# A change to a kernel

A Trainium2 kernel in Tile for eight cores. Each change is traced through the code before it is run; then its result is given, and at the end why.

## The inputs

From the reference program:

~~~python
D_MODEL = 1024
BATCH = 1
SEQ = 256
DEPTH = 2
N_HYB = (DEPTH + 1) // 2
N_REC = DEPTH // 2
NORM_EPS = 1e-6
CONV_K = 4
D_FF = 2816
D_SSM = D_MODEL
SSM_HEAD_DIM = 64
SSM_HEADS = D_SSM // SSM_HEAD_DIM
SSM_GROUPS = 2
SSM_STATE = 128
SSM_CONV_DIM = D_SSM + 2 * SSM_GROUPS * SSM_STATE
SSD_CHUNK = 128
FOX_HEAD_DIM = 128
FOX_HEADS = 8
D_FOX = FOX_HEADS * FOX_HEAD_DIM
Q_BLOCK = 128
HYB_IN = D_SSM + SSM_CONV_DIM + SSM_HEADS + 3 * D_FOX + FOX_HEADS
D_RNN = D_MODEL
RNN_BLOCKS = 8
RNN_BLOCK = D_RNN // RNN_BLOCKS
RG_LRU_C = 8.0
kernel_name = "hybrid_ssd_fox_rglru_macaron_sandwich"
~~~

The reference program's inputs, by name, type and shape, before any split over the cores:

~~~text
x: bfloat16 [1, 256, 1024]
norm_g: bfloat16 [2, 6, 1024]
ffn_w_in: bfloat16 [2, 2, 1024, 5632]
ffn_w_out: bfloat16 [2, 2, 2816, 1024]
hyb_w_in: bfloat16 [1, 1024, 5656]
ssm_conv_w: bfloat16 [1, 4, 1536]
ssm_conv_b: bfloat16 [1, 1536]
ssm_dt_bias: bfloat16 [1, 16]
ssm_a_log: bfloat16 [1, 16]
ssm_d: bfloat16 [1, 16]
ssm_norm_g: bfloat16 [1, 1024]
fox_b_f: bfloat16 [1, 8]
hyb_w_out: bfloat16 [1, 2048, 1024]
rec_w_in: bfloat16 [1, 1024, 2048]
rec_conv_w: bfloat16 [1, 4, 1024]
rec_conv_b: bfloat16 [1, 1024]
rec_w_a: bfloat16 [1, 8, 128, 128]
rec_b_a: bfloat16 [1, 1024]
rec_w_x: bfloat16 [1, 8, 128, 128]
rec_b_x: bfloat16 [1, 1024]
rec_lambda: bfloat16 [1, 1024]
rec_w_out: bfloat16 [1, 1024, 1024]
~~~

## The kernel

This version passes the check below. Parts that the changes do not touch are left out, as marked.

~~~python
import contextlib
import numpy as np
import concourse.bass as bass
from concourse import mybir
BF = mybir.dt.bfloat16
I32 = mybir.dt.int32
F32 = mybir.dt.float32
ALU = mybir.AluOpType
ACT = mybir.ActivationFunctionType
AX = mybir.AxisListType
ALL = ("core_a", "core_b", "hbm")
P = 128
NC = 8
NT = 128
TS = NT // NC
D = 1024
DC = 8
FF = 352
FP = 384
EPS = 1e-6
NEG = -1.0e30
def input_shard_spec():
# ... lines 23 to 38 left out
def kernel(tc, ins, outs):
# ... lines 40 to 74 left out
    ):
        def st(shape, dt, name):
            return S.tile(shape, dt, name=name)
# ... lines 78 to 80 left out
        def kt(shape, dt, name, bufs=None):
            return K.tile(shape, dt, name=name, tag=shared_tag.get(name, name), bufs=1 if name in one_buf and name not in shared_tag else bufs)
        def mm_t(dt=F32, n=512, tag="mm", bufs=3):
            return PS.tile([P, n], dt, name=tag, tag=tag, bufs=bufs)
# ... lines 85 to 98 left out
        ident = cbt[:, 0:128]
        ones = cbt[:, 128:256]
        maskU = cbt[:, 256:384]
        sel = cbt[:, 384:400]
        win = {}
        wout = {}
        for i in range(2):
            win[i] = W.tile([P, DC, 2, FP], BF, name=f"win{i}")
            nc.vector.memset(win[i][:, :, :, FF:FP], 0.0)
            wout[i] = W.tile([P, 3, D], BF, name=f"wout{i}")
            nc.vector.memset(wout[i][96:128, 2, :], 0.0)
        todo = []
        def queue_load(dst, src, first):
            todo.append((dst, src, first))
        def load_now(n):
            for _ in range(n):
                dst, src, _f = todo.pop(0)()
                nc.sync.dma_start(out=dst, in_=src)
        def load_after(gate, n):
            for _ in range(n):
                dst, src, first = todo.pop(0)()
                nc.gpsimd.tensor_copy(out=first, in_=gate)
                nc.sync.dma_start(out=dst, in_=src)
# ... lines 122 to 125 left out
            def lin(g):
                if g == 0:
                    if i > 1:
                        win[i] = win[i - 2]
                t = win[i]
                return t[:, :, g, 0:FF], src[:, :, bass.ds(pid_s * FF + g * 2816, FF)], t[0:1, 0, g, 0:1]
            def lout(k):
                if k == 0:
                    if i > 1:
                        wout[i] = wout[i - 2]
                o = wout[i]
                if k == 0:
                    return o[:, 0:2, :], wsrc[0:256, :].rearrange("(m p) f -> p m f", p=P), o[0:1, 0, 0:1]
                return o[0:96, 2, :], wsrc[256:352, :], o[0:1, 2, 0:1]
# ... lines 140 to 168 left out
        hwin = W.tile([P, DC, 7, P], BF, name="hwin")
        wdf = W.tile([P, DC, 3], BF, name="wdf")
        nc.sync.dma_start(out=wdf[:, :, 0:2], in_=hw[:, :, bass.ds(pid_s * 2 + 2560, 2)])
        nc.sync.dma_start(out=wdf[:, :, 2:3], in_=hw[:, :, bass.ds(pid_s + 5648, 1)])
        hwout = W.tile([P, 2, D], BF, name="hwout")
        def simple(dst, src, first):
            todo.append(lambda: (dst, src, first))
# ... lines 176 to 184 left out
        rwin = W.tile([P, DC, 2, P], BF, name="rwin")
# ... lines 186 to 188 left out
        rwa = W.tile([P, 2, P], BF, name="rwa")
        simple(rwa[:, 0, :], ins["rec_w_a"][0, 0], rwa[0:1, 0, 0:1])
        simple(rwa[:, 1, :], ins["rec_w_x"][0, 0], rwa[0:1, 1, 0:1])
        rwout = W.tile([P, D], BF, name="rwout")
# ... lines 193 to 200 left out
        NS = 6
        snd = [[st([P, D + 2 * s], BF, f"snd{s}_{h}") for h in range(2)] for s in range(2)]
        rcv = [[st([P, D + 2 if s == 1 else D], BF, f"rcv{s}_{h}") for h in range(2)] for s in range(NS)]
        rcvF = [st([P, D], BF, f"rcvF{h}") for h in range(2)]
        agr = [[st([P, NC, P], BF, f"agr{s}_{h}") for h in range(2)] for s in range(NS - 1)]
        fin = [st([P, D], BF, f"fin{h}") for h in range(2)]
        shared = [t[:] for r in rcv for t in r] + [t[:] for r in agr for t in r] + [t[:] for t in fin] + [t[:] for t in rcvF]
        with tc.collective(replica_groups=[list(range(8))], shared_outs=shared, sems=4 * NS + 2) as cc:
            sem_i = [0]
            def exch(dst, src, **pat):
                s = cc.sems[sem_i[0]]
                sem_i[0] += 1
                inc = cc.remote_dma_broadcast_einops(dst, src, remote_sem=s, **pat)
                cc.wait_inc(s, inc, acquire=[dst])
            epsc = st([P, 1], F32, "epsc")
            nc.vector.memset(epsc[:], EPS)
            coef = [st([P, 3, TS], F32, f"coef{h}") for h in range(2)]
            for h in range(2):
                nc.vector.memset(coef[h][:, 0, :], 1.0)
            phase = {"ld": None, "ops": []}
            def lut(**kw):
                with tc.issue_after(phase["ld"].ins) if phase["ld"] else contextlib.nullcontext():
                    phase["ops"].append(nc.scalar.activation(**kw))
            def new_phase(name):
                with contextlib.ExitStack() as stack:
                    for i in phase["ops"][-16:]:
                        stack.enter_context(tc.issue_after(i.ins))
                    phase["ld"] = nc.scalar.preload_act_table_set(name)
                phase["ops"] = []
            def newton_rsqrt(dst, v, y, t):
                hs_ = (slice(0, P // 2), slice(P // 2, P))
                nc.vector.tensor_scalar(out=y[:].bitcast(I32), in0=v[:].bitcast(I32), scalar1=-0.5, scalar2=1597463007.0, op0=ALU.mult, op1=ALU.add)
                for k in range(2):
                    for c in hs_:
                        nc.vector.tensor_tensor(out=t[:, c], in0=y[:, c], in1=v[:, c], op=ALU.mult)
                    for c in hs_:
                        nc.vector.scalar_tensor_tensor(out=t[:, c], in0=t[:, c], scalar=-0.5, in1=y[:, c], op0=ALU.mult, op1=ALU.mult)
                    for c in hs_:
                        nc.vector.scalar_tensor_tensor(out=(y if k == 0 else dst)[:, c], in0=t[:, c], scalar=1.5, in1=y[:, c], op0=ALU.add, op1=ALU.mult)
            def warm(gate, n, tag="y"):
                t = mm_t(tag=tag, bufs={"y": 2, "mm": 3}[tag])
                for _ in range(n):
                    nc.tensor.matmul(t[:], ones, gate, start=True, stop=True)
            gT = st([P, 12, DC], F32, "gT")
            def gain_setup():
                gps = PS.tile([P, 96], BF, name="gps", tag="ss", bufs=1)
                nc.tensor.transpose(gps[:], gst[:], ident[0:96, 0:96])
                nc.vector.tensor_copy(out=gT[:], in_=gps[:].rearrange("p (n c) -> p n c", c=DC))
            def gain_half():
                for l in range(2):
                    for j in (1, 5):
                        n = l * 6 + j
                        nc.vector.tensor_scalar(out=gT[:, n, :], in0=gT[:, n, :], scalar1=0.5, scalar2=None, op0=ALU.mult)
            def gb(l, j, n):
                return gT[:, l * 6 + j, :].unsqueeze(2).to_broadcast([P, DC, n])
            xn0 = []
            x0_exp = []
            x0_dr = []
            def x0_stat(h):
                junk = snd[0][h]
                ssum = kt([P, 1], F32, "ssum")
                if h == 0:
                    nc.scalar.activation(out=junk[:], in_=xtok[h][:], func=ACT.Square, accum_out=ssum[:])
                else:
                    nc.vector.scalar_tensor_tensor(out=junk[:], in0=xtok[h][:], scalar=1.0, in1=xtok[h][:], op0=ALU.mult, op1=ALU.mult, accum_out=ssum[:])
                r = kt([P, 1], F32, "r0")
                nc.scalar.activation(out=r[:], in_=ssum[:], func=ACT.Ln, scale=1.0 / D, bias=epsc[:])
                nc.scalar.activation(out=r[:], in_=r[:], func=ACT.Exp, scale=-0.5)
                dr = kt([P, P], BF, "dr")
                nc.vector.tensor_scalar(out=dr[:], in0=ident, scalar1=r[:], scalar2=None, op0=ALU.mult)
                x0_dr.append(dr)
            def x0_norm(h):
                dr = x0_dr[h]
                xt = st([P, DC, P], BF, f"xn0_{h}")
                xps = [mm_t(tag="y", bufs=2) for _ in range(2)] if h == 0 else [mm_t(tag=g, bufs=1) for g in ("yr", "ss2")]
                for c in range(DC):
                    nc.tensor.matmul(xps[c // 4][:, (c % 4) * P:(c % 4 + 1) * P], xtok[h][:, c * P:(c + 1) * P], dr[:], start=True, stop=True)
                nc.vector.tensor_tensor(out=xt[:, 0:4, :], in0=xps[0][:].rearrange("p (c t) -> p c t", c=4),
                                        in1=gT[:, 0, 0:4].unsqueeze(2).to_broadcast([P, 4, P]), op=ALU.mult)
                for c in (4, 5):
                    nc.scalar.activation(out=xt[:, c, :], in_=xps[1][:, (c - 4) * P:(c - 3) * P], func=ACT.Copy, scale=gT[:, 0, c:c + 1])
                nc.vector.tensor_tensor(out=xt[:, 6:8, :], in0=xps[1][:, 2 * P:4 * P].rearrange("p (c t) -> p c t", c=2),
                                        in1=gT[:, 0, 6:8].unsqueeze(2).to_broadcast([P, 2, P]), op=ALU.mult)
                xn0.append(xt)
            xres, stk = [None, None], [None, None]
            def carry(h, x):
                xres[h] = x
                k = kt([P, DC, 3, TS], BF, f"stk{h}")
                nc.scalar.activation(out=k[:, :, 0, :], in_=x[:], func=ACT.Square)
                stk[h] = k
            def own_setup():
                xop = PS.tile([P, DC, 2 * TS], BF, name="xop", tag="ss", bufs=1)
                for c in range(DC):
                    nc.tensor.transpose(xop[:, c, :], xown[:, c * P:(c + 1) * P], ident[0:2 * TS, 0:2 * TS])
                for h in range(2):
                    t = kt([P, DC, TS], F32, f"xres{h}", bufs=2)
                    nc.vector.tensor_copy(out=t[:], in_=xop[:, :, h * TS:(h + 1) * TS])
                    carry(h, t)
            def act_in(s, h):
                if s == 0:
                    return lambda c: xn0[h][:, c, :]
                t = agr[s - 1][h]
                return lambda c: t[:, :, c * TS:(c + 1) * TS]
            last_mm = [None]
            pin = []
            def send(s, h, ys, copy0=nc.vector.tensor_copy):
                o = snd[s % 2][h]
                e0 = copy0(out=o[:, 0:512], in_=ys[0][:])
                e1 = nc.scalar.copy(out=o[:, 512:1024], in_=ys[1][:])
                pin[:] = [last_mm[0], e0, e1]
                exch(rcv[s][h][:], o[:, 0:D], rearrange="R (S a) f -> S (R a) f")
                load_after(o[0:1, 0:1], release.get((s, "a", h), 0))
            def ffn_pre(s, i, h):
# ... lines 314 to 317 left out
                def gate(m):
                    ps = mm_t()
                    pss.append(ps)
                    for c in range(DC):
                        nc.tensor.matmul(ps[:, 0:P], w[:, c, 0, m * P:(m + 1) * P], xin(c), start=(c == 0), stop=(c == DC - 1))
                    gcs.append(kt([P, P], F32, "tm", bufs=3))
                    sgs.append(kt([P, P], F32, "th", bufs=3))
                    nc.vector.tensor_scalar(out=gcs[m][:], in0=ps[:, 0:P], scalar1=-43.0, scalar2=None, op0=ALU.max)
                def sig(m, k):
                    if k == 1:
                        lut(out=sgs[m][:], in_=sgs[m][:], func=ACT.Ln, bias=1.0)
                    else:
                        lut(out=sgs[m][:], in_=(sgs if k else gcs)[m][:], func=ACT.Exp, scale=-1.0)
                def silu(m):
                    gs = kt([P, P], F32, "h1", bufs=3)
                    nc.gpsimd.tensor_tensor(out=gs[:], in0=gcs[m][:], in1=sgs[m][:], op=ALU.mult)
                    gss.append(gs)
                def up(m):
                    for c in range(DC):
                        nc.tensor.matmul(pss[m][:, P:2 * P], w[:, c, 1, m * P:(m + 1) * P], xin(c), start=(c == 0), stop=(c == DC - 1))
                def glu(m):
                    nc.vector.tensor_tensor(out=hT[:, m, :], in0=gss[m][:], in1=pss[m][:, P:2 * P], op=ALU.mult)
                gate(0)
                yield
                sig(0, 0)
                gate(1)
                sig(0, 1)
                sig(1, 0)
                yield
                gate(2)
                sig(0, 2)
                silu(0)
                yield
                sig(1, 1)
                sig(2, 0)
                yield
                up(0)
                sig(1, 2)
                silu(1)
                sig(2, 1)
                yield
                glu(0)
                sig(2, 2)
                silu(2)
                yield
                up(1)
                glu(1)
                yield
                up(2)
                yield
                glu(2)
                yield
                ys = [mm_t(tag="y", bufs=2) for _ in range(2)]
                for m in range(3):
                    for n in range(2):
                        last_mm[0] = nc.tensor.matmul(ys[n][:], hT[:, m, :], wo[:, m, n * 512:(n + 1) * 512], start=(m == 0), stop=(m == 2))
                    if m < 2:
                        yield
                send(s, h, ys)
                yield
            xbs = [None, None]
            def post(s, h, gpost, gnext, gnn):
                rc = rcv[s][h]
                if s == 1:
                    pgn = PS.tile([P, 1], F32, name="pgn", tag="ss", bufs=1)
                    for k in range(2):
                        nc.tensor.matmul(pgn[:], gmask, rc[:, D + k:D + k + 1], start=(k == 0), stop=(k == 1))
                    rg = kt([P, 1], F32, "rgc")
                    lut(out=rg[:], in_=pgn[:], func=ACT.Ln, scale=1.0 / 512, bias=epsc[:])
                    lut(out=rg[:], in_=rg[:], func=ACT.Exp, scale=-0.5)
                    yield
                    selr = kt([P, TS], BF, "selr")
                    nc.vector.tensor_scalar(out=selr[:], in0=sel, scalar1=rg[:], scalar2=None, op0=ALU.mult)
                    yield
                yr = PS.tile([P, DC, TS], F32, name="yr", tag="yr", bufs=1)
                if s == 1:
                    for c in range(DC):
                        nc.tensor.matmul(yr[:, c, :], rcvF[h][:, c * P:(c + 1) * P], sel, start=True, stop=False)
                        nc.tensor.matmul(yr[:, c, :], rc[:, c * P:(c + 1) * P], selr[:], start=False, stop=True)
                else:
                    for c in range(DC):
                        nc.tensor.matmul(yr[:, c, :], rc[:, c * P:(c + 1) * P], sel, start=True, stop=True)
                sq = kt([P, DC, TS], BF, "sq")
                nc.scalar.activation(out=sq[:], in_=yr[:], func=ACT.Square)
                yg = kt([P, DC, TS], F32, "yg")
                nc.vector.tensor_tensor(out=yg[:], in0=yr[:], in1=gb(*gpost, TS), op=ALU.mult)
                last = gnext is None
                x = xres[h]
                if not last:
                    k = stk[h]
                    nc.gpsimd.tensor_tensor(out=k[:, :, 2, :], in0=yg[:], in1=yg[:], op=ALU.mult)
                yield
                s1 = PS.tile([P, TS], F32, name="s1", tag="ss", bufs=1)
                for c in range(DC):
                    nc.tensor.matmul(s1[:], ones, sq[:, c, :], start=(c == 0), stop=(c == DC - 1))
                cf_ = coef[h]
                ln1 = kt([P, TS], F32, "ln1")
                lut(out=ln1[:], in_=s1[:], func=ACT.Ln, scale=1.0 / D, bias=epsc[:])
                if not last:
                    nc.vector.scalar_tensor_tensor(out=k[:, :, 1, :], in0=yg[:], scalar=2.0, in1=x[:], op0=ALU.mult, op1=ALU.mult)
                yield
                lut(out=cf_[:, 1, :], in_=ln1[:], func=ACT.Exp, scale=-0.5)
                r1 = cf_[:, 1, :].unsqueeze(1).to_broadcast([P, DC, TS])
                if not last:
                    lut(out=cf_[:, 2, :], in_=ln1[:], func=ACT.Exp, scale=-1.0)
                t = kt([P, DC, TS], F32, "t2")
                nc.vector.tensor_tensor(out=t[:], in0=yg[:], in1=r1, op=ALU.mult)
                yield
                if last:
                    xn = kt([P, DC, TS], BF, "xfin")
                    nc.vector.tensor_tensor(out=xn[:], in0=t[:], in1=x[:], op=ALU.add)
                    tps = [PS.tile([TS, 512], BF, name="tp", tag=g, bufs=1) for g in ("yr", "ss2")]
                    for c in range(DC):
                        nc.tensor.transpose(tps[c // 4][:, (c % 4) * P:(c % 4 + 1) * P], xn[:, c, :], ident)
                    ob = snd[0][h][0:TS, :]
                    nc.vector.tensor_copy(out=ob[:, 0:512], in_=tps[0][:])
                    nc.scalar.copy(out=ob[:, 512:1024], in_=tps[1][:])
                    exch(fin[h][:], ob, repeat="R a f -> S (R a) f")
                    nc.sync.dma_start(out=out[0, h * P:(h + 1) * P, :], in_=fin[h][:])
                    yield
                    return
                s2 = PS.tile([P, 3, TS], F32, name="s2", tag="ss2", bufs=1)
                for c in range(DC):
                    nc.tensor.matmul(s2[:].rearrange("p k t -> p (k t)"), ones, k[:, c, :, :].rearrange("p k t -> p (k t)"), start=(c == 0), stop=(c == DC - 1))
                q = kt([P, 3, TS], F32, "q")
                nc.vector.tensor_tensor(out=q[:], in0=s2[:], in1=cf_[:], op=ALU.mult)
                yield
                v2 = kt([P, TS], F32, "v2")
                nc.vector.tensor_reduce(out=v2[:], in_=q[:].rearrange("p k t -> p t k"), axis=AX.X, op=ALU.add)
                xn = kt([P, DC, TS], F32, f"xres{h}", bufs=2)
                nc.vector.tensor_tensor(out=xn[:], in0=t[:], in1=x[:], op=ALU.add)
                r2 = kt([P, TS], F32, "r2")
                lut(out=r2[:], in_=v2[:], func=ACT.Ln, scale=1.0 / D, bias=epsc[:])
                yield
                t1 = kt([P, DC, TS], F32, "t1")
                nc.vector.tensor_tensor(out=t1[:], in0=xn[:], in1=gb(*gnext, TS), op=ALU.mult)
                yield
                lut(out=r2[:], in_=r2[:], func=ACT.Exp, scale=-0.5)
                xb = kt([P, DC, TS], BF, "xb")
                nc.vector.tensor_tensor(out=xb[:], in0=t1[:], in1=r2[:].unsqueeze(1).to_broadcast([P, DC, TS]), op=ALU.mult)
                exch(agr[s][h][:], xb[:].rearrange("p c t -> p (c t)"), repeat="R p f -> S p R f")
                load_after(xb[0:1, 0, 0:1], release.get((s, "g", h), 0))
                yield
                if gnn is not None:
                    carry(h, xn)
                else:
                    xres[h] = xn
                yield
            Xp = acol = b3 = cbuf = dcol = dgr = dgs = pT = ph = pps = rbuf = cl5 = pR = None
            def mixer_setup():
                nonlocal Xp, cbuf, dgs, pT, pps, rbuf
                pps = PS.tile([P, 16], F32, name="pps", tag="y", bufs=2)
                nc.tensor.matmul(pps[:], pst[:], psel[:], start=True, stop=True)
                pT = st([P, 16], F32, "pT")
                nc.vector.tensor_copy(out=pT[:], in_=pps[:])
                dgs = st([P, 15, P], BF, "dgs")
                for j in range(15):
                    if j % 2:
                        nc.scalar.activation(out=dgs[:, j, :], in_=ident, func=ACT.Copy, scale=pT[:, j:j + 1])
                    else:
                        nc.vector.tensor_scalar(out=dgs[:, j, :], in0=ident, scalar1=pT[:, j:j + 1], scalar2=None, op0=ALU.mult)
                cbuf = st([P, 3, 3 + 2 * P], BF, "cbuf")
                nc.vector.memset(cbuf[:, :, 0:3], 0.0)
                rbuf = st([P, 3 + 2 * P], BF, "rbuf")
                nc.vector.memset(rbuf[:, 0:3], 0.0)
                Xp = [st([P, 2, P], BF, f"Xp{h}") for h in range(2)]
                for h in range(2):
                    nc.vector.memset(Xp[h][:], 0.0)
            def mixer_setup2():
                nonlocal acol, b3, dcol
                b3 = st([3, 1], F32, "b3")
                nc.vector.tensor_tensor(out=b3[:], in0=bst[:], in1=c3t[:, 387:388], op=ALU.mult)
                nc.vector.tensor_tensor(out=wdf[:], in0=wdf[:], in1=cft[:, 256:259].unsqueeze(1).to_broadcast([P, DC, 3]), op=ALU.mult)
                acol = st([P, 2], F32, "acol")
                nc.scalar.activation(out=acol[:], in_=hs[:], func=ACT.Exp)
                nc.vector.tensor_scalar(out=acol[:], in0=acol[:], scalar1=-1.0, scalar2=None, op0=ALU.mult)
                dcol = st([P, 1], F32, "dcol")
                nc.vector.tensor_copy(out=dcol[:], in_=dsk[:])
            def rec_setup():
                nonlocal dgr, cl5, pR, ph
                ppr = PS.tile([P, 8], BF, name="ppr", tag="y", bufs=2)
                nc.tensor.transpose(ppr[:], pstr[:], ident[0:8, 0:8])
                pR = st([P, 8], F32, "pR")
                nc.vector.tensor_copy(out=pR[:], in_=ppr[:])
# ... lines 502 to 504 left out
                for j in range(5):
                    nc.vector.tensor_scalar(out=dgr[:, j, :], in0=ident, scalar1=pR[:, j:j + 1], scalar2=None, op0=ALU.mult)
                lb = st([P, 3], F32, "lb")
                nc.scalar.activation(out=lb[:, 0:1], in_=pR[:, 7:8], func=ACT.Abs)
                nc.scalar.activation(out=lb[:, 0:1], in_=lb[:, 0:1], func=ACT.Exp, scale=-1.0)
                nc.scalar.activation(out=lb[:, 0:1], in_=lb[:, 0:1], func=ACT.Ln, bias=1.0)
                nc.vector.tensor_scalar(out=lb[:, 1:2], in0=pR[:, 7:8], scalar1=-1.0, scalar2=0.0, op0=ALU.mult, op1=ALU.max)
                nc.vector.tensor_tensor(out=lb[:, 2:3], in0=lb[:, 0:1], in1=lb[:, 1:2], op=ALU.add)
                cl5 = st([P, 2], F32, "cl5")
                nc.vector.tensor_scalar(out=cl5[:, 0:1], in0=lb[:, 2:3], scalar1=-4.0, scalar2=None, op0=ALU.mult)
# ... lines 515 to 522 left out
            sndF = xtok
            sndS = snd[1]
            def hyb_pre(s, h):
                xin = act_in(s, h)
# ... lines 527 to 530 left out
                T = {}
                def tmp(name, shape, dt=F32, **kw):
                    T[name] = kt(shape, dt, name, **kw)
                    return T[name]
                def ptile(key, tag, shape=(P, 512), dt=F32):
                    T[key] = PS.tile(list(shape), dt, name=key, tag=tag, bufs={"mm": 3, "y": 2}.get(tag, 1))
                    return T[key]
                def proj(o, j):
                    for c in range(DC):
                        nc.tensor.matmul(o, hwin[:, c, j, :], xin(c), start=(c == 0), stop=(c == DC - 1))
                def conv(o, j):
                    for k in range(4):
                        nc.tensor.matmul(o, dgs[:, 4 * j + k, :], cbuf[:, j, t0 + k:t0 + k + P], start=(k == 0), stop=False)
                    nc.tensor.matmul(o, dgs[:, 12 + j, :], ones, start=False, stop=True)
                def f_B():
                    proj(ptile("p1", "mm")[:, P:2 * P], 1)
                def f_C():
                    proj(T["p1"][:, 2 * P:3 * P], 2)
                    nc.scalar.copy(out=cbuf[:, 1:3, 3 + t0:3 + t0 + P], in_=T["p1"][:, P:3 * P].rearrange("p (j t) -> p j t", j=2))
                def f_x():
                    p1x = ptile("p1x", "y", (P, P))
                    proj(p1x[:], 0)
                    nc.vector.tensor_copy(out=cbuf[:, 0, 3 + t0:3 + t0 + P], in_=p1x[:])
                def f_pd():
                    pd = ptile("pd", "y", (3, P))
                    for c in range(DC):
                        nc.tensor.matmul(pd[:], wdf[:, c, :], xin(c), start=(c == 0), stop=(c == DC - 1))
                    dtx, ab, mx0 = tmp("dtx", [3, P]), tmp("ab", [3, P]), tmp("mx0", [3, P])
                    nc.scalar.activation(out=dtx[:], in_=pd[:], func=ACT.Identity, bias=b3[:])
                def f_ab():
                    lut(out=T["ab"][:], in_=T["dtx"][:], func=ACT.Abs)
                    nc.vector.tensor_scalar(out=T["mx0"][:], in0=T["dtx"][:], scalar1=0.0, scalar2=None, op0=ALU.max)
                def f_dt():
                    ab = T["ab"]
                    lut(out=ab[:], in_=ab[:], func=ACT.Exp, scale=-1.0)
                    lut(out=ab[:], in_=ab[:], func=ACT.Ln, bias=1.0)
                def f_cs():
                    dt3, cum3 = tmp("dt3", [3, P]), tmp("cum3", [3, P])
                    nc.vector.tensor_tensor(out=dt3[:], in0=T["mx0"][:], in1=T["ab"][:], op=ALU.add)
                    nc.vector.tensor_tensor_scan(out=cum3[:], data0=c3t[:, 388:516], data1=dt3[:], initial=0.0, op0=ALU.mult, op1=ALU.add)
                def f_q():
                    proj(ptile("p2", "mm")[:, 0:P], 4)
                def f_k():
                    proj(T["p2"][:, P:2 * P], 5)
                def f_qk():
                    nc.vector.tensor_copy(out=qk[h][:].rearrange("p j t -> p (j t)"), in_=T["p2"][:, 0:2 * P])
                def f_conv():
                    pcb = ptile("pcb", "mm")
                    for j in range(3):
                        conv(pcb[:, j * P:(j + 1) * P], j)
                    gcb = tmp("gcb", [P, 3 * P], bufs=1)
                    tmp("sgb", [P, 3 * P], bufs=1)
                    nc.vector.tensor_scalar(out=gcb[:], in0=pcb[:, 0:3 * P], scalar1=-43.0, scalar2=None, op0=ALU.max)
                def f_e1():
                    lut(out=T["sgb"][:], in_=T["gcb"][:], func=ACT.Exp, scale=-1.0)
                def f_e2():
                    lut(out=T["sgb"][:], in_=T["sgb"][:], func=ACT.Ln, bias=1.0)
                def f_e3():
                    lut(out=T["sgb"][:], in_=T["sgb"][:], func=ACT.Exp, scale=-1.0)
                def f_cum():
                    pcum, pcol = ptile("pcum", "mm"), ptile("pcol", "ss", (P, 6))
                    cum3 = T["cum3"]
                    nc.tensor.matmul(pcol[:, 0:3], cum3[:], c3t[:, 384:387], start=True, stop=True)
                    nc.tensor.matmul(pcol[:, 3:6], T["dt3"][:], c3t[:, 384:387], start=True, stop=True)
                    for j in range(3):
                        nc.tensor.matmul(pcum[:, j * P:(j + 1) * P], c3t[:, j * P:(j + 1) * P], cum3[:], start=True, stop=True)
                def f_cols():
                    nc.scalar.copy(out=cl[:], in_=T["pcol"][:])
                    if h == 0:
                        nc.scalar.copy(out=kb1[:, 0:P], in_=T["pcum"][:, 2 * P:3 * P])
                def f_kb():
                    pcum = T["pcum"]
                    if h == 0:
                        nc.vector.tensor_tensor(out=kb[:, 0:P], in0=pcum[:, 2 * P:3 * P], in1=negm, op=ALU.add)
                        nc.vector.tensor_copy(out=last0[:], in_=pcum[:].rearrange("p (j t) -> p j t", t=P)[:, 0:3, P - 1])
                    else:
                        nc.vector.scalar_tensor_tensor(out=kb[:, P:2 * P], in0=pcum[:, 2 * P:3 * P], scalar=last0[:, 2:3], in1=negm, op0=ALU.add, op1=ALU.add)
                def f_seg():
                    if h == 1:
                        bc = tmp("bc", [P, 2])
                        nc.vector.tensor_tensor(out=bc[:], in0=last0[:, 0:2], in1=cols[0][:, 0:2], op=ALU.subtract)
                        nc.vector.tensor_tensor(out=bc[:], in0=bc[:], in1=acol[:], op=ALU.mult)
                    seg = tmp("seg", [P, 2, P])
                    for j in range(2):
                        nc.vector.tensor_scalar(out=seg[:, j, :], in0=T["pcum"][:, j * P:(j + 1) * P], scalar1=cl[:, j:j + 1], scalar2=0.0, op0=ALU.subtract, op1=ALU.max)
                def f_L():
                    L = tmp("L", [P, 2, P])
                    for j in range(2):
                        lut(out=L[:, j, :], in_=T["seg"][:, j, :], func=ACT.Exp, scale=acol[:, j:j + 1])
                def f_L1():
                    L1 = tmp("L1", [P, 2, P])
                    for j in range(2):
                        lut(out=L1[:, j, :], in_=T["pcum"][:, j * P:(j + 1) * P], func=ACT.Exp, scale=acol[:, j:j + 1], bias=T["bc"][:, j:j + 1])
                def f_v():
                    proj(ptile("p3", "y")[:, 0:P], 6)
                def f_z():
                    proj(T["p3"][:, P:2 * P], 3)
                def f_zc():
                    nc.vector.tensor_scalar(out=tmp("zc", [P, P])[:], in0=T["p3"][:, P:2 * P], scalar1=-43.0, scalar2=None, op0=ALU.max)
                def f_vt():
                    nc.scalar.copy(out=tmp("vt", [P, P], BF)[:], in_=T["p3"][:, 0:P])
                def f_z1():
                    lut(out=tmp("zz", [P, P])[:], in_=T["zc"][:], func=ACT.Exp, scale=-1.0)
                def f_z2():
                    lut(out=T["zz"][:], in_=T["zz"][:], func=ACT.Ln, bias=1.0)
                def f_z3():
                    zz = T["zz"]
                    lut(out=zz[:], in_=zz[:], func=ACT.Exp, scale=-1.0)
                    nc.gpsimd.tensor_tensor(out=zz[:], in0=zz[:], in1=T["zc"][:], op=ALU.mult)
                def f_pv():
                    pv = ptile("pv", "y", (P, P), BF)
                    nc.tensor.transpose(pv[:], T["vt"][:], ident)
                    nc.scalar.copy(out=vn[h][:], in_=pv[:])
                def f_sx():
                    sgb, gcb = T["sgb"], T["gcb"]
                    nc.gpsimd.tensor_tensor(out=sx[h][:, 0, :], in0=sgb[:, 0:P], in1=gcb[:, 0:P], op=ALU.mult)
                    nc.vector.tensor_tensor(out=sx[h][:, 1:3, :].rearrange("p j t -> p (j t)"), in0=sgb[:, P:3 * P], in1=gcb[:, P:3 * P], op=ALU.mult)
                def f_al():
                    ptile("pS", "mm")
                    ptile("pg", "mm")
                def f_S():
                    pS = T["pS"]
                    for b in range(h + 1):
                        nc.tensor.matmul(pS[:, b * P:(b + 1) * P], qk[h][:, 0, :], qk[b][:, 1, :], start=True, stop=True)
                    lg = tmp("lg", [P, 2, P])[:].rearrange("p b t -> p (b t)")
                    nc.vector.scalar_tensor_tensor(out=lg[:, 0:nk], in0=pS[:, 0:nk], scalar=float(128 ** -0.5), in1=kb[:, 0:nk], op0=ALU.mult, op1=ALU.add)
                def f_mx():
                    lg = T["lg"][:].rearrange("p b t -> p (b t)")
                    nc.vector.tensor_reduce(out=tmp("mx", [P, 1])[:], in_=lg[:, 0:nk], axis=AX.X, op=ALU.max, negate=True)
                def f_pe():
                    pe, rs = tmp("pe", [P, 2 * P]), tmp("rs", [P, 1])
                    lg = T["lg"][:].rearrange("p b t -> p (b t)")
                    lut(out=pe[:, 0:nk], in_=lg[:, 0:nk], func=ACT.Exp, bias=T["mx"][:], accum_out=rs[:])
                def f_pn():
                    ri, pn = tmp("ri", [P, 1]), tmp("pn", [P, 2 * P], BF)
                    nc.vector.reciprocal(out=ri[:], in_=T["rs"][:])
                    nc.vector.tensor_scalar(out=pn[:, 0:nk], in0=T["pe"][:, 0:nk], scalar1=ri[:], scalar2=None, op0=ALU.mult)
                def f_G():
                    pg = T["pg"]
                    for b in range(h + 1):
                        nc.tensor.matmul(pg[:, b * P:(b + 1) * P], sx[b][:, 1, :], sx[h][:, 2, :], start=True, stop=True)
                    nc.vector.tensor_tensor(out=tmp("gmk", [P, P])[:], in0=pg[:, h * P:(h + 1) * P], in1=maskU, op=ALU.mult)
                def f_px():
                    px = ptile("px", "y", (P, P), BF)
                    nc.tensor.transpose(px[:], sx[h][:, 0, :], ident)
                    for j in range(2):
                        nc.scalar.activation(out=Xp[h][:, j, 64 * j:64 * j + 64], in_=px[:, 64 * j:64 * j + 64], func=ACT.Copy, scale=cl[:, 3 + j:4 + j])
                def f_M():
                    nc.vector.tensor_tensor(out=tmp("M", [P, 2, P], BF)[:], in0=T["L"][:], in1=T["gmk"][:].unsqueeze(1).to_broadcast([P, 2, P]), op=ALU.mult)
                def f_M1():
                    nc.vector.tensor_tensor(out=tmp("M1", [P, 2, P], BF)[:], in0=T["L1"][:], in1=T["pg"][:, 0:P].unsqueeze(1).to_broadcast([P, 2, P]), op=ALU.mult)
                def f_pt():
                    pt = ptile("pt", "y", (P, 2 * P), BF)
                    for b in range(h + 1):
                        nc.tensor.transpose(pt[:, b * P:(b + 1) * P], T["pn"][:, b * P:(b + 1) * P], ident)
                    nc.vector.tensor_copy(out=tmp("pts", [P, 2 * P], BF)[:, 0:nk], in_=pt[:, 0:nk])
                def f_po():
                    po = ptile("po", "y", (P, P))
                    for b in range(h + 1):
                        nc.tensor.matmul(po[:], vn[b][:], T["pts"][:, b * P:(b + 1) * P], start=(b == 0), stop=(b == h))
                    nc.scalar.copy(out=tmp("obh", [P, P], BF)[:], in_=po[:])
                def f_py():
                    py = ptile("py", "y", (P, P))
                    Ms = [(h, "M")] + ([(0, "M1")] if h else [])
                    for b, m in Ms:
                        for j in range(2):
                            nc.tensor.matmul(py[:], Xp[b][:, j, :], T[m][:, j, :], start=(b == h and j == 0), stop=(m == Ms[-1][1] and j == 1))
                    nc.vector.scalar_tensor_tensor(out=tmp("y1", [P, P])[:], in0=sx[h][:, 0, :], scalar=dcol[:], in1=py[:], op0=ALU.mult, op1=ALU.add)
                def f_ysm():
                    nc.vector.scalar_tensor_tensor(out=tmp("ysm", [P, P], BF)[:], in0=T["y1"][:], scalar=pT[:, 15:16], in1=T["zz"][:], op0=ALU.mult, op1=ALU.mult)
                    nc.vector.tensor_tensor(out=tmp("y2", [P, P])[:], in0=T["y1"][:], in1=T["zz"][:], op=ALU.mult)
                def f_sqy():
                    nc.scalar.activation(out=tmp("sqy", [P, P], BF)[:], in_=T["y2"][:], func=ACT.Square)
                def f_oF():
                    ysF = [mm_t(), mm_t()] if h else [mm_t(tag="y", bufs=2) for _ in range(2)]
                    for n in range(2):
                        nc.tensor.matmul(ysF[n][:], T["obh"][:], hwout[:, 1, n * 512:(n + 1) * 512], start=True, stop=True)
                    oF = sndF[h]
                    nc.vector.tensor_copy(out=oF[:, 0:512], in_=ysF[0][:])
                    nc.scalar.copy(out=oF[:, 512:1024], in_=ysF[1][:])
                    exch(rcvF[h][:], oF[:], rearrange="R (S a) f -> S (R a) f")
                    if h == 1:
                        load_after(oF[0:1, 0:1], release.get((s, "a", h), 0))
                def f_oS():
                    pr = ptile("pr", "ss", (P, 1))
                    ysS = [mm_t(tag="y", bufs=2) for _ in range(2)] if h else [mm_t(tag=g, bufs=1) for g in ("yr", "ss2")]
                    for n in range(2):
                        nc.tensor.matmul(ysS[n][:], T["ysm"][:], hwout[:, 0, n * 512:(n + 1) * 512], start=True, stop=True)
                    nc.tensor.matmul(pr[:], T["sqy"][:], ones[:, 0:1], start=True, stop=True)
                    o = sndS[h]
                    nc.vector.tensor_copy(out=o[:, D:D + 1], in_=pr[:])
                    nc.scalar.copy(out=o[:, 512:1024], in_=ysS[1][:])
                    nc.vector.tensor_copy(out=o[:, 0:512], in_=ysS[0][:])
                    nc.vector.tensor_tensor(out=o[:, D + 1:D + 2], in0=pr[:], in1=o[:, D:D + 1], op=ALU.subtract)
                    exch(rcv[s][h][:], o[:], rearrange="R (S a) f -> S (R a) f")
                    if h == 0:
                        load_after(o[0:1, 0:1], release.get((s, "a", h), 0))
                return {k[2:]: f for k, f in locals().items() if k.startswith("f_")}
            hsc = [st([P, P], F32, f"hsc{h}") for h in range(2)]
            def rec_pre(s, h):
                xin = act_in(s, h)
                ps = mm_t()
                def proj(j):
                    for c in range(DC):
                        nc.tensor.matmul(ps[:, j * P:(j + 1) * P], rwin[:, c, j, :], xin(c), start=(c == 0), stop=(c == DC - 1))
                proj(1)
                t0 = h * P
                nc.scalar.copy(out=rbuf[:, 3 + t0:3 + t0 + P], in_=ps[:, P:2 * P])
                yield
                pc = mm_t()
                for k in range(4):
                    nc.tensor.matmul(pc[:, 0:P], dgr[:, k, :], rbuf[:, t0 + k:t0 + k + P], start=(k == 0), stop=False)
                nc.tensor.matmul(pc[:, 0:P], dgr[:, 4, :], ones, start=False, stop=True)
                xc = kt([P, P], BF, "xc")
                nc.scalar.copy(out=xc[:], in_=pc[:, 0:P])
                yield
                gsb = kt([P, P], F32, "gsb")
                x2 = kt([P, P], F32, "x2")
# ... lines 749 to 754 left out
                def gate_in():
                    proj(0)
                    nc.scalar.copy(out=gsb[:], in_=ps[:, 0:P])
                    nc.scalar.activation(out=x2[:], in_=ps[:, 0:P], func=ACT.Square)
                    nc.gpsimd.tensor_scalar(out=x2[:], in0=x2[:], scalar1=0.044715, scalar2=1.0, op0=ALU.mult, op1=ALU.add)
                    nc.gpsimd.tensor_tensor(out=x3[:], in0=x2[:], in1=gsb[:], op=ALU.mult)
                def gates():
                    pg = mm_t()
                    for j in range(2):
                        nc.tensor.matmul(pg[:, j * P:(j + 1) * P], rwa[:, j, :], xc[:], start=True, stop=True)
                    lut(out=th[:, 0, :], in_=pg[:, 0:P], func=ACT.Tanh, scale=0.5, bias=ph[:, 5:6])
                    lut(out=th[:, 1, :], in_=pg[:, P:2 * P], func=ACT.Tanh, scale=0.5, bias=ph[:, 6:7])
                    lut(out=tt[:], in_=th[:, 0, :], func=ACT.Tanh, scale=cl5[:, 1:2], bias=cl5[:, 1:2])
                    lut(out=a[:], in_=th[:, 0, :], func=ACT.Exp, scale=cl5[:, 0:1], bias=cl5[:, 0:1])
                    nc.gpsimd.tensor_scalar(out=ix[:], in0=th[:, 1, :], scalar1=1.0, scalar2=None, op0=ALU.add)
                    nc.gpsimd.tensor_tensor(out=ix[:], in0=ix[:], in1=xc[:], op=ALU.mult)
                    nc.gpsimd.tensor_tensor(out=ix[:], in0=ix[:], in1=tt[:], op=ALU.mult)
                if h == 0:
                    gate_in()
                    yield
                    gates()
                    lut(out=tg[:], in_=x3[:], func=ACT.Tanh, scale=float(np.sqrt(2.0 / np.pi)))
                    yield
                else:
                    gates()
                    yield
                    gate_in()
                    yield
                    lut(out=tg[:], in_=x3[:], func=ACT.Tanh, scale=float(np.sqrt(2.0 / np.pi)))
                d1 = kt([P, P], F32, "d1")
                nc.vector.scalar_tensor_tensor(out=d1[:], in0=tt[:], scalar=1.0, in1=tt[:], op0=ALU.add, op1=ALU.mult)
                w = kt([P, P], F32, "wT")
                rt0 = kt([P, P], F32, "rt0")
                rt1 = kt([P, P], F32, "rt1")
                newton_rsqrt(w, d1, rt0, rt1)
                uu = kt([P, P], F32, "uu")
                nc.vector.tensor_tensor(out=uu[:], in0=ix[:], in1=w[:], op=ALU.mult)
                g2 = kt([P, P], F32, "g2")
                nc.gpsimd.tensor_scalar(out=tg[:], in0=tg[:], scalar1=1.0, scalar2=None, op0=ALU.add)
                nc.gpsimd.tensor_tensor(out=g2[:], in0=tg[:], in1=gsb[:], op=ALU.mult)
                nc.vector.tensor_tensor_scan(out=hsc[h][:], data0=a[:], data1=uu[:], initial=(0.0 if h == 0 else hsc[0][:, P - 1:P]), op0=ALU.mult, op1=ALU.add)
                hr = kt([P, P], BF, "hr")
                nc.vector.scalar_tensor_tensor(out=hr[:], in0=hsc[h][:], scalar=float(0.25 * np.sqrt(2.0)), in1=g2[:], op0=ALU.mult, op1=ALU.mult)
                yield
                ys = [mm_t(tag="y", bufs=2) for _ in range(2)]
                for n in range(2):
                    nc.tensor.matmul(ys[n][:], hr[:], rwout[:, n * 512:(n + 1) * 512], start=True, stop=True)
                send(s, h, ys, nc.vector.tensor_copy if h else nc.scalar.copy)
                yield
            gains = [((0, 1), (0, 2)), ((0, 3), (0, 4)), ((0, 5), (1, 0)), ((1, 1), (1, 2)), ((1, 3), (1, 4)), ((1, 5), None)]
            def post_gen(s, h):
                gp, gn = gains[s]
                return post(s, h, gp, gn, gains[s + 1][1] if s + 1 < len(gains) else None)
            def pre_gen(s, h):
                if s == 1:
                    return hyb_pre(s, h)
                if s == 4:
                    return rec_pre(s, h)
                return ffn_pre(s, {0: 0, 2: 1, 3: 2, 5: 3}[s], h)
            def run(order, streams):
                for t in " ".join(" ".join([t.split("*")[0]] * int(t.split("*")[1])) if "*" in t else t for t in order.split()).split():
                    if "." in t:
                        streams[t[0]][t[2:]]()
                    elif t in calls:
                        calls[t]()
                    else:
                        next(streams[t])
            def low(fn):
                def go():
                    with tc.high_priority(offset=-250):
                        fn()
                return go
            def after_send(fn):
                def go():
                    with contextlib.ExitStack() as stack:
                        for i in pin:
                            stack.enter_context(tc.issue_after(i.ins))
                        fn()
                return go
            calls = {"par2": after_send(mixer_setup2), "rec": low(rec_setup), "set0": lambda: new_phase("exp_and_others"), "set6": lambda: new_phase("natural_log_exp_and_others"), "own": after_send(own_setup), "w": lambda: warm(cbt[:, 0:128].unsqueeze(1).to_broadcast([P, 4, P]), 6),
                     "w2": lambda: warm(cbt[:, 0:128].unsqueeze(1).to_broadcast([P, 4, P]), 2),
                     "m5": lambda: warm(cbt[:, 0:128].unsqueeze(1).to_broadcast([P, 4, P]), 5, "mm"),
                     "m2": lambda: warm(cbt[:, 0:128].unsqueeze(1).to_broadcast([P, 4, P]), 2, "mm"),
                     "gs": gain_setup, "x0A": lambda: (x0_stat(0), x0_norm(0), gain_half()), "sB": lambda: x0_stat(1), "x0B": lambda: x0_norm(1), "par": after_send(mixer_setup),
                     "warm": lambda: warm(cbt[:, 0:128].unsqueeze(1).to_broadcast([P, 4, P]), 3)}
            ffn = "A z A z A z A A z A z A z A A z A z A*2 B*5 a B B a a B "
            tail = "a B B a B a*2 B a "
            orders = [
                "gs warm x0A w2 A*3 sB A*6 x0B A*3 own B*5 a B B a a B a B B a B a par2 a*2 B w2 par",
                "A.pd A.ab A.B z A.dt A.C z A.cs A.x z z z z z A.q A.conv A.e1 A.cum z A.e2 A.cols A.e3 A.seg A.L A.al A.sx A.k A.v A.z A.zc A.vt A.z1 A.qk A.G A.px A.z2 A.M A.z3 A.kb A.S B.pd A.py A.mx B.ab A.ysm A.pe A.sqy "
                "B.B B.C A.pn A.oS B.dt B.x A.pv B.q A.pt B.cs B.conv A.po B.e1 A.oF B.e2 B.cum B.k B.cols B.e3 B.seg B.L B.al B.sx B.qk B.kb B.v B.G B.px B.z a B.M B.S B.L1 B.zc B.mx B.z1 B.M1 a B.pe B.z2 B.py B.z3 B.pn a B.vt "
                "B.pv B.ysm a B.pt B.sqy a B.po B.oS a B.oF a a a a w2 w2 b w",
                "z z A z A z A A z A z A z A z A A z A A*2 B*5 a B B a a B " + tail + "rec warm",
                ffn + tail + "warm",
                "A z A z z A z*4 set0 A z A w B*4 A B set6 a*3 B a*5 m5 b m2 b b m2",
                "A z A z z A z A z A*8 B*5 a B B a a B B*4 w2 a b*3 w2 b",
            ]
            manual = mybir.EngineType.DVE, mybir.EngineType.Activation, mybir.EngineType.Pool
            with tc.manual_schedule(engines={mybir.EngineType.PE}):
                prev = None
                for s in range(6):
                    streams = {"A": pre_gen(s, 0), "B": pre_gen(s, 1), "a": post_gen(s, 0), "b": post_gen(s, 1), "z": prev}
                    with tc.manual_schedule(engines=set(manual)) if s > 0 else contextlib.nullcontext():
                        run(orders[s], streams)
                    prev = streams["b"]
                    for k in ("" if s == 1 else "AB") + ("ab" if s == 5 else "a"):
                        assert next(streams[k], "end") == "end", (s, k)
~~~

## The check

Each version is built for the chip and then run in the instruction-level simulator with its race detector on. The run must end, and the outputs must be finite and agree with the reference within bounds. A version can fail by a data race, a semaphore race, a deadlock, NaN or inf, wrong values, a read of memory that it has not written, or a refusal by the build. The simulator fills memory that was never written with NaN and refuses most reads of bytes that still belong to an earlier tile. Tile gives a tile its slot at its first write; tiles of one tag take their slots in the order in which the code first writes them, while other ready work may be reordered; a deadlock over slots is found when the kernel is built.

## Change 1, to the kernel above

~~~diff
--- before.py
+++ after.py
@@ -376,6 +376,39 @@
                 send(s, h, ys)
                 yield
             xbs = [None, None]
+            def post_last(s, h, gpost):
+                x = xres[h]
+                xbf = kt([P, DC, TS], BF, "xb")
+                nc.vector.tensor_copy(out=xbf[:], in_=x[:])
+                xps = PS.tile([TS, D], BF, name="xps", tag="yr", bufs=1)
+                for c in range(DC):
+                    nc.tensor.transpose(xps[:, c * P:(c + 1) * P], xbf[:, c, :], ident)
+                xT = kt([TS, D], BF, "xT")
+                nc.vector.tensor_copy(out=xT[:], in_=xps[:])
+                yield
+                yr = PS.tile([P, DC, TS], F32, name="yr", tag="yr", bufs=1)
+                for c in range(DC):
+                    nc.tensor.matmul(yr[:, c, :], rcv[s][h][:, c * P:(c + 1) * P], sel, start=True, stop=True)
+                sq = kt([P, DC, TS], BF, "sq")
+                nc.scalar.activation(out=sq[:], in_=yr[:], func=ACT.Square)
+                yg = kt([P, DC, TS], BF, "ygb")
+                nc.vector.tensor_tensor(out=yg[:], in0=yr[:], in1=gb(*gpost, TS), op=ALU.mult)
+                yield
+                s1 = PS.tile([TS, 1], F32, name="s1", tag="ss", bufs=1)
+                for c in range(DC):
+                    nc.tensor.matmul(s1[:], sq[:, c, :], ones[:, 0:1], start=(c == 0), stop=(c == DC - 1))
+                ygT = PS.tile([TS, D], BF, name="ygT", tag="ss2", bufs=1)
+                for c in range(DC):
+                    nc.tensor.transpose(ygT[:, c * P:(c + 1) * P], yg[:, c, :], ident)
+                r = kt([TS, 1], F32, "rlast")
+                lut(out=r[:], in_=s1[:], func=ACT.Ln, scale=1.0 / D, bias=epsc[0:TS, :])
+                lut(out=r[:], in_=r[:], func=ACT.Exp, scale=-0.5)
+                yield
+                ob = snd[0][h][0:TS, :]
+                nc.vector.scalar_tensor_tensor(out=ob, in0=ygT[:], scalar=r[:], in1=xT[:], op0=ALU.mult, op1=ALU.add)
+                exch(fin[h][:], ob, repeat="R a f -> S (R a) f")
+                nc.sync.dma_start(out=out[0, h * P:(h + 1) * P, :], in_=fin[h][:])
+                yield
             def post(s, h, gpost, gnext, gnn):
                 rc = rcv[s][h]
                 if s == 1:
@@ -423,19 +456,6 @@
                 t = kt([P, DC, TS], F32, "t2")
                 nc.vector.tensor_tensor(out=t[:], in0=yg[:], in1=r1, op=ALU.mult)
                 yield
-                if last:
-                    xn = kt([P, DC, TS], BF, "xfin")
-                    nc.vector.tensor_tensor(out=xn[:], in0=t[:], in1=x[:], op=ALU.add)
-                    tps = [PS.tile([TS, 512], BF, name="tp", tag=g, bufs=1) for g in ("yr", "ss2")]
-                    for c in range(DC):
-                        nc.tensor.transpose(tps[c // 4][:, (c % 4) * P:(c % 4 + 1) * P], xn[:, c, :], ident)
-                    ob = snd[0][h][0:TS, :]
-                    nc.vector.tensor_copy(out=ob[:, 0:512], in_=tps[0][:])
-                    nc.scalar.copy(out=ob[:, 512:1024], in_=tps[1][:])
-                    exch(fin[h][:], ob, repeat="R a f -> S (R a) f")
-                    nc.sync.dma_start(out=out[0, h * P:(h + 1) * P, :], in_=fin[h][:])
-                    yield
-                    return
                 s2 = PS.tile([P, 3, TS], F32, name="s2", tag="ss2", bufs=1)
                 for c in range(DC):
                     nc.tensor.matmul(s2[:].rearrange("p k t -> p (k t)"), ones, k[:, c, :, :].rearrange("p k t -> p (k t)"), start=(c == 0), stop=(c == DC - 1))
@@ -804,6 +824,8 @@
             gains = [((0, 1), (0, 2)), ((0, 3), (0, 4)), ((0, 5), (1, 0)), ((1, 1), (1, 2)), ((1, 3), (1, 4)), ((1, 5), None)]
             def post_gen(s, h):
                 gp, gn = gains[s]
+                if gn is None:
+                    return post_last(s, h, gp)
                 return post(s, h, gp, gn, gains[s + 1][1] if s + 1 < len(gains) else None)
             def pre_gen(s, h):
                 if s == 1:
@@ -846,8 +868,8 @@
                 "B.pv B.ysm a B.pt B.sqy a B.po B.oS a B.oF a a a a w2 w2 b w",
                 "z z A z A z A A z A z A z A z A A z A A*2 B*5 a B B a a B " + tail + "rec warm",
                 ffn + tail + "warm",
-                "A z A z z A z*4 set0 A z A w B*4 A B set6 a*3 B a*5 m5 b m2 b b m2",
-                "A z A z z A z A z A*8 B*5 a B B a a B B*4 w2 a b*3 w2 b",
+                "A z A z z A z*4 set0 A z A w B*4 A B set6 a*3 B a*5 m5 b m2 b b",
+                "A z A z z A z A z A*8 B*5 a a B B a B B*4 a b w2 b*3",
             ]
             manual = mybir.EngineType.DVE, mybir.EngineType.Activation, mybir.EngineType.Pool
             with tc.manual_schedule(engines={mybir.EngineType.PE}):
~~~

### Trace

1. The hunks in order.
   - Hunk 1 adds `post_last`. It uses PSUM tags "yr" (`xps`, then `yr`), "ss" (`s1` as [16,1]) and "ss2" (`ygT`). Its SBUF tags are "xb" (reused), "xT", "sq" (reused), "ygb" and "rlast". It writes `snd[0][h]`, fills `fin[h]` by `exch`, and stores to `out`.
   - Hunk 2 removes the `if last:` tail of `post`, with tag "xfin" and the two `tp` tiles.
   - Hunk 3 makes `post_gen` return `post_last(s, h, gp)` when `gn is None`, so only for s=5.
   - Hunk 4 drops a trailing `m2` from order 4 and rewrites the tail of order 5.

2. Generator counts come first, since `run` calls `next` without a default and stage 5 asserts the end of A, B, a and b.
   - `ffn_pre` prints 12 yields: nine through `glu(2)`, two inside the m loop, and one after `send`. Lines 314 to 317 are left out.
   - The new order 5 gives A four singles plus `A*8`, which is 12. B gets 5+2+1+4 = 12.
   - `post_last` yields after `xT`, after `yg`, after `r` and after the store, so 4 times. The string has `a a`, `a`, `a` for 4, and `b`, `b*3` for 4.
   - The following `next` ends each generator, so the asserts hold.

3. Stream z in stage 5 is `post(4,1)`, which has 8 yields when s is neither 1 nor last. Order 4 still has three `b`, since only `m2` left, and order 5 has five `z`, giving 8. Is `xres[1]` set by then? The eighth `next` runs `xres[h] = xn`, because `gains[5][1]` is None. For h=0, order 4 has `a*3` and `a*5`, also 8. `post_last` is a generator, so `x = xres[h]` is read at its first `next`, after both assignments. It therefore sees the residual after stage 4.

4. The bytes behind `x`: `xn = kt([P, DC, TS], F32, f"xres{h}", bufs=2)` is written from `t` and `x` in `post(4,h)`. No later "xres" tile is made, so the slot is not taken from under the new DVE copy into `xbf`. `xbf` has the shape [128,8,16] BF of the former "xb" tile, and the slot change is ordered after the earlier tile's readers. Those readers are the stage-4 broadcast and a possible `load_after`. The copy can wait there, but the broadcast does not need anything from stage 5's `a`.

5. `xps` is [16,1024] BF: 1024 × 2 = 2048 bytes, exactly one bank. Each transpose takes [128,16] and writes [16,128] at byte offsets 0, 256, ..., 1792. The Trainium skill's PSUM page says two-byte transposes write 4-byte pairs, which is exact for unit-step, even, aligned runs; 128 columns satisfy that. Input and output are both BF. Such transposes clear the bank's bits, but nothing in `xps` accumulates. `xT` reads all 16 × 1024 elements, all written.

6. Could tag "yr" with one buffer lock up? First writes go: `post(4,1)`'s `yr`, then `xps` of a, `yr` of a, `xps` of b, `yr` of b.
   - `xps` of a is released after the `xT` copy, which precedes the second `a` on DVE.
   - `yr` of a is released after `Square` and the multiply to `yg`, both issued before the first `b`.
   - PE's fixed order puts a's `yr` matmuls right after a's transposes, with the `xT` copy needing only those transposes.
   There is no cycle.

7. Does the second `a`, now placed before B's step 6, stall a core against its peers? The `yr` matmuls on PE wait for `rcv[5][0]`. Every core issues A's `send` at A's twelfth step, before `B*5`. That send needs PE, DVE and ACT work placed earlier, and nothing from B's steps 6 to 12. PE and DVE sit idle until the data lands, then B goes on. The "mm" tiles held by B's three gates are not needed by a; this costs time only.

8. Tags "ss" and "ss2" in stage 5: z writes `s2` at its fourth step, and `q` reads it there. `ygT` follows much later and is released by a's `scalar_tensor_tensor`; b's `ygT` comes after that. `s1` of a is released by the Ln. The two tags are different banks, so `s1` accumulation (`start=(c == 0)`) is not disturbed by the `ygT` transposes between its end and its read. The separation of banks closes this.

9. Shapes of the statistic: `matmul(s1[:], sq[:, c, :], ones[:, 0:1])` has stationary [128,16] and moving [128,1], giving [16,1]. Over eight c it sums 1024 squares per token, and `scale=1.0 / D` turns that into the mean. The bias `epsc[0:TS, :]` is [16,1] and was memset. Ln, then Exp with -0.5, gives the reciprocal root, and `set6` in order 4 made the set holding both the active one.

10. The last DVE instruction: `in0=ygT` is the only PSUM tensor, as the PSUM page requires of VectorE. `xT`, `r` and `ob` are in SBUF, starting at partition 0. `ygT` is 2048 bytes, one bank. The result is (y·g)·r + x, with token on partition and feature c·128+p on the free axis, the same layout the removed `tps` code built. The gain is `gb(1, 5)`, halved in `gain_half` as before.

11. Does the rounding hurt? The removed tail computed the sum in fp32 and rounded it once to BF for its transpose. Now `xbf` and `yg` are each rounded, then the sum is formed and rounded again. That adds two relative errors of about 2^-9 at the last step only, with no accumulation afterwards. The square sum still comes from the fp32 `yr` rounded into "sq", as earlier. This is a small loss beside the BF matmuls upstream.

12. `ob = snd[0][h][0:TS, :]` has one writer now instead of two. The previous user is stage 4's send from `snd[4 % 2]`, an exchange through `exch` on a tracked tile; stage 5's send uses `snd[1]`. The write needs `rcv[5][h]`, so it comes late. `exch(fin[h][:], ...)` acquires `fin`, and the store to `out` reads it afterwards. Semaphore count: 12 `rcv`, 2 `rcvF`, 10 `agr` and 2 `fin` make 26, and `sems=4 * NS + 2` is 26.

13. The warm calls: the removed `m2` had no reader. The new `w2` writes "y" after B's `ys`; the copies that release those banks precede it in B's twelfth step. The first `b` before it uses tag "yr" and does not hold "y". No wait disappears with the removed tail other than those of its own tiles.

14. Space: "xT" adds 2048 bytes per buffer and "ygb" 256; "rlast" is small and "xfin" (256) goes. The default buffer count of `K` and the tables `one_buf` and `shared_tag` are left out, so the total cannot be formed; growth is a few KiB. Neither shown line nor tag makes the new names collide.

15. Weighing: no fault followed from the counts, banks, tags, semaphores or arithmetic. The riskiest new access is the reuse of the single "yr" bank by `xps` and then `yr` inside one generator, closed by `nc.vector.tensor_copy(out=xT[:], in_=xps[:])` standing before the yield. What remains open is the SBUF total and the slight extra rounding. The forecast is that the version passes.

Verdict before the run: it passes the check (chance of passing: 85 in 100).

### Result

The version passed the check.

## Why change 1 passed

A near version deadlocked:

~~~text
concourse.bass_interp.DeadlockException: Deadlock detected!
Tile xps_2321 (needed by I-2322, InstMatmult from kernel.py::385) is waiting for a slot of tag 'mm' of pool 'ps' (bufs=3); all of that tag's slots are held by mm_2263, mm_2276, mm_2290.
If the tiles on a line above must be live at the same time, raise bufs= for their tag or give some of them another tag.
Core 0, ins I-2323, InstMatmult from kernel.py::385 deadlocked waiting for instruction I-2322, InstMatmult from kernel.py::385 to start in instruction I-2323
Core 0, ins I-2324, InstMatmult from kernel.py::385 deadlocked waiting for instruction I-2322, InstMatmult from kernel.py::385 to start in instruction I-2324
[cut]
~~~

From that version to this one:

~~~diff
--- before.py
+++ after.py
@@ -381,5 +381,5 @@
                 xbf = kt([P, DC, TS], BF, "xb")
                 nc.vector.tensor_copy(out=xbf[:], in_=x[:])
-                xps = PS.tile([TS, D], BF, name="xps", tag="mm", bufs=3)
+                xps = PS.tile([TS, D], BF, name="xps", tag="yr", bufs=1)
                 for c in range(DC):
                     nc.tensor.transpose(xps[:, c * P:(c + 1) * P], xbf[:, c, :], ident)
~~~

The riskiest place is the first `a` of order 5, issued after `B*5`. By then `ffn_pre` for B has run `gate(0)`, `gate(1)` and `gate(2)`, each taking a tile by `ps = mm_t()`, so all three "mm" slots are taken. Each is held until its `glu(m)` reads `pss[m][:, P:2 * P]`, and `glu(0)` is B's sixth step, after `a a`.

The near version put `xps` on `tag="mm", bufs=3`. Its message says `xps_2321` waits for a slot held by `mm_2263`, `mm_2276` and `mm_2290`; these are likely B's three gate tiles, since A's twelve steps have ended. PE, DVE, ACT and Pool keep written order under `tc.manual_schedule`. The `xT` copy needs `xps` and stands on DVE before `glu(0)`, which alone could free the first slot: a cycle.

The line that prevents it is `xps = PS.tile([TS, D], BF, name="xps", tag="yr", bufs=1)`. The previous "yr" tile is that of `post(4,1)`, read by `Square` and the `yg` multiply in its first step, the first `b` of order 4. Nothing behind the `a` holds that slot. The rule, from the message and the code: a tile waits for a slot of its tag, and that slot must not be freed by an instruction ordered behind the waiter.

On a chip. No chip run of this version is shown, and a pass in the simulator leaves that open.

The trace in hindsight. Steps 6 and 7 decided it: step 6 lists the "yr" tiles in order, and step 7 sees that B's three gates hold the "mm" tiles while `a` needs none. Step 6 does not say what frees the "yr" of `post(4,1)`; its readers are in that generator's first step, in order 4.

Step 13 has a false word: "The new `w2`". The old tail of order 5 already had two, and the new one keeps one, moved. Other counts hold: 12 yields in `ffn_pre`, 4 in `post_last`, 8 in `post(4,1)`, 26 semaphores, 2048 bytes for `xps`.

Step 2 leaned on left-out lines 314 to 317, and step 14 on left-out buffer tables. The pass settles the SBUF total and the rounding of step 11 within the check.

To carry over. When a generator is interleaved into another's steps under a fixed engine order, check for each new PSUM tile which tiles of its tag are live at that point and whether the reader that frees a slot is written behind the new tile's first write or its consumer.
